# A change to a kernel

A Trainium2 kernel in Tile. Each change is traced through the code before it is run; then its result is given, and at the end why.

## The inputs

From the reference program:

~~~python
D_MODEL = 1024
BATCH = 1
SEQ = 512
DEPTH = 1
DEC_BATCH = 8
DEC_SEQ = 16
PAST_LEN = 512
CHUNK = 64
EPS = 1e-6
LRU_WIDTH = 512
LRU_BLOCKS = 8
LRU_BLOCK_DIM = LRU_WIDTH // LRU_BLOCKS
CONV_W = 4
LRU_C = 8.0
N_HEADS = 8
N_KV_HEADS = 2
HEAD_DIM = 64
GQ = N_HEADS // N_KV_HEADS
ATTN_WIDTH = N_HEADS * HEAD_DIM
KV_WIDTH = N_KV_HEADS * HEAD_DIM
WINDOW = 128
WINDOW_CHUNKS = WINDOW // CHUNK
MIX_WIDTH = LRU_WIDTH + ATTN_WIDTH
IN_WIDTH = 2 * LRU_WIDTH + ATTN_WIDTH + 2 * KV_WIDTH
PEER_HEADS = 8
N_KEYS = 128
N_EXPERTS = N_KEYS * N_KEYS
PEER_TOPK = 16
D_QUERY = 256
D_HALF = D_QUERY // 2
PEER_BLOCK = 128
kernel_name = "hymba_rglru_swa_sink_peer_stream_step"
~~~

The reference program's inputs, by name, type and shape:

~~~text
x_prompt: float32 [1, 512, 1024]
x_sample: float32 [8, 16, 1024]
cache_attn_k: float32 [1, 8, 128, 2, 64]
cache_attn_v: float32 [1, 8, 128, 2, 64]
state_conv: float32 [1, 8, 3, 512]
state_lru: float32 [1, 8, 512]
ln1_g: float32 [1, 1024]
w_in: float32 [1, 1024, 1792]
conv_w: float32 [1, 4, 512]
conv_b: float32 [1, 512]
lru_wa: float32 [1, 8, 64, 64]
lru_ba: float32 [1, 512]
lru_wi: float32 [1, 8, 64, 64]
lru_bi: float32 [1, 512]
lru_lambda: float32 [1, 512]
q_norm_g: float32 [1, 64]
k_norm_g: float32 [1, 64]
attn_sinks: float32 [1, 8]
g_lru_out: float32 [1, 512]
g_attn_out: float32 [1, 512]
w_out: float32 [1, 1024, 1024]
ln2_g: float32 [1, 1024]
peer_w_query: float32 [1, 1024, 2048]
peer_sub_keys1: float32 [1, 128, 128]
peer_sub_keys2: float32 [1, 128, 128]
peer_u: float32 [1, 16384, 1024]
peer_v: float32 [1, 16384, 1024]
~~~

## The kernel

This version passes the check below. Parts that the changes do not touch are left out, as marked.

~~~python
from contextlib import ExitStack
import concourse.bass as bass
import concourse.tile as tile
from concourse import mybir
from concourse._compat import with_exitstack
F32 = mybir.dt.float32
F32R = mybir.dt.float32r
F16 = mybir.dt.float16
I32 = mybir.dt.int32
U32 = mybir.dt.uint32
AF = mybir.ActivationFunctionType
ALU = mybir.AluOpType
AX = mybir.AxisListType
P = 128
D = 1024
KD = D // P
S = 512
NB, TS = 8, 16
T = S + NB * TS
NT = T // P
H2 = T // 2
EPS = 1e-6
LW = 512
CT = LW // P
SEG = TS + 3
UL = S + 3 + NB * SEG
XL = UL - 3
SB0 = S + 3
HD = 64
NH, PH, NK, TK = 8, 8, 128, 16
NE = NK * NK
ND = S // P
TG = 16
NCH = S // TG
OB = 8
JG = 8
# ... lines 37 to 42 stand in the diff
    nc = tc.nc
    V, A, G, PE = nc.vector, nc.scalar, nc.gpsimd, nc.tensor
    def open_pool(name, bufs=1, **kw):
        cm = tc.tile_pool(name=name, bufs=bufs, **kw)
        return cm.__enter__(), lambda: cm.__exit__(None, None, None)
    ctx.enter_context(tc.manual_schedule())
    const = ctx.enter_context(tc.tile_pool(name="const", bufs=1))
    stream = ctx.enter_context(tc.tile_pool(name="stream", bufs=2))
    sh = ctx.enter_context(tc.tile_pool(name="sh", bufs=1))
    big = ctx.enter_context(tc.tile_pool(name="big", bufs=1))
    pss, close_pss = open_pool("pss", 1, space=bass.MemoryType.PSUM)
    dram = ctx.enter_context(tc.tile_pool(name="dram", bufs=1, space=bass.MemoryType.DRAM))
    def wide():
        return pss.tile([P, 2, 512], F32, name="pa", tag="pa", bufs=2)
    def bank():
        return pss.tile([P, 512], F32, name="pb", tag="pb", bufs=4)
    def flat(ps):
        return ps.rearrange("p a b -> p (a b)")
    def load(name, shape):
        t = const.tile(shape, F32, name=name)
# ... lines 63 to 69 stand in the diff
    ones = const.tile([P, P], F32, name="ones")
    V.memset(ones, 1.0)
    mhalf = const.tile([P, 5 * 4], F32, name="mhalf")
    V.memset(mhalf, -0.5)
    def load_slab(src):
        raw = stream.tile([P, 2048], F32, name="raw", tag="raw")
        nc.sync.dma_start(raw if len(src.shape) == 2 else raw.rearrange("p (a b) -> p a b", a=2), src)
        return raw
    def high(raw):
        wh = stream.tile([P, 2048], F32R, name="wh", tag="wh")
        A.activation(wh, raw, AF.Copy)
        return wh
    def low(raw, wh, eng):
        wl = stream.tile([P, 2048], F32R, name="wl", tag="wl")
        eng.tensor_sub(wl, raw, wh.bitcast(F32))
        return wl
    def parts(raw, eng):
        wh = high(raw)
        return kc((wh, low(raw, wh, eng)))
    def kc(w, c=256):
        return [x.rearrange("p (k c) -> p k c", c=c) for x in w]
    def proj_T(ps, w, xh, xl, c, ks=range(KD)):
        wh, wl = w
        cs = slice(c * P, (c + 1) * P)
# ... lines 94 to 98 left out
    class Rstd:
        def __init__(self, wk, parts, n, ps=None):
            self.wk, self.parts, self.n, self.m = wk, parts, n, 0
            self.ps = bank() if ps is None else ps
        def square(self, src, on_pool=False):
            sq = self.wk.tile([P, UL], F32, name="sq", tag="sq", bufs=2)[:, :T]
            if on_pool:
                G.tensor_mul(sq, src, src)
            else:
                A.activation(sq, src, AF.Square)
            return sq
        def add(self, sq):
            for t in range(NT):
                PE.matmul(self.ps[:, t:t + 1], sq[:, t * P:(t + 1) * P], ones[:, 0:1],
                          start=(self.m == 0 and t == 0),
                          stop=(self.m == self.parts - 1 and t == NT - 1), skip_group_check=True)
            self.m += 1
        def rows(self):
            wk = self.wk
            v = wk.tile([P, NT], F32, name="rv", tag="rv", bufs=2)
            V.tensor_scalar(v, self.ps[:, :NT], 1.0 / self.n, EPS, op0=ALU.mult, op1=ALU.add)
            r = wk.tile([P, NT], F32, name="rr", tag="rr", bufs=2)
            G.tensor_tensor(r, v, mhalf[:, :NT], ALU.pow)
            return r
        def spread(self, r):
            wk = self.wk
            dg = wk.tile([P, NT, P], F32, name="dg", tag="t640", bufs=3)
            V.tensor_mul(dg, ident[:, None, :].to_broadcast([P, NT, P]),
                         r[:, :, None].to_broadcast([P, NT, P]))
            rb = wk.tile([P, T], F32, name="rb", tag="rb")
            for t0, t1 in ((0, 4), (4, 5)):
                pr = bank()[:, :(t1 - t0) * P]
# ... lines 131 to 146 stand in the diff
    kv_ps = [kv_ps[t // 2][:, t % 2, :256] for t in range(4)] + [bank()[:, :256]]
    def project_rows(w, k, t, ps):
        wh, wl = w
        ts_ = slice(t * P, (t + 1) * P)
        for n, (a, b) in enumerate(((xh, wh), (xl, wh), (xh, wl))):
            PE.matmul(ps, a[:, k, ts_], b[:, k, :],
                      start=(k == 0 and n == 0), stop=(k == KD - 1 and n == 2))
    w_kv = [stream.tile([P, 2048], dt, name=tag, tag=tag) for tag, dt in (("raw", F32), ("wh", F32R), ("wl", F32R))]
    sq = None
    for k in range(KD):
# ... lines 157 to 166 left out
                               op0=ALU.mult, op1=ALU.subtract)
        for t in range(NT):
            project_rows(kc(w_kv[1:]), k, t, kv_ps[t])
        if sq is not None:
# ... lines 171 to 184 stand in the diff
        bd = wk.tile([P, CT, P], F32, name=name)
        V.memset(bd, 0.0)
        gates.append(bd)
    qo = big.tile([P, KD, T], F32, name="qo", tag="acc")
    qT, oT = qo[:, 0:4, :], qo[:, 4:8, :]
    kT = wk.tile([P, 2, T], F32, name="kT")
    v_sb = wk.tile([P, NT, P], F32, name="v_sb")
    qkv, stats = {}, {}
    def heads_rows(c, t, ps):
        nh = 4 if c < 2 else 2
        if t == 0:
# ... lines 196 to 202 stand in the diff
        nh = 4 if c < 2 else 2
        raw, ss = qkv[c], stats[c]
        V.tensor_scalar(ss, ss, 1.0 / HD, EPS, op0=ALU.mult, op1=ALU.add)
        rq = wk.tile([P, NT, nh], F32, name="rq", tag="rq", bufs=2)
# ... lines 207 to 212 stand in the diff
            for t in range(t0, t1):
                PE.transpose(pt[:, (t - t0) * P:(t - t0 + 1) * P],
                             src[:, t, 2 * pair:2 * pair + 2, :].rearrange("p h d -> p (h d)"), ident)
# ... lines 216 to 222 stand in the diff
        for s in range(2):
            nc.sync.dma_start(bd[s * 64:(s + 1) * 64, :, s * 64:(s + 1) * 64], i[name][s])
    twice = wk.tile([P, NT, 4, HD], F32, name="twice", tag="twice")
# ... lines 226 to 246 stand in the diff
        rows = slice(b * TS, (b + 1) * TS)
        nc.sync.dma_start(o["nks"][b, P - TS:, :], kn[rows, 1].rearrange("p h d -> p (h d)"))
# ... lines 249 to 266 stand in the diff
    nsink_s = wk.tile([P, 1], F32, name="nsink_s")
    c8 = wk.tile([P, CT], F32, name="c8")
    nc8 = wk.tile([P, CT], F32, name="nc8")
# ... lines 270 to 274 left out
        A.activation(sp[0], sp[0], AF.Exp, scale=-1.0)
        V.tensor_scalar(sp[1], sp[0], 2.0, None, op0=ALU.add)
# ... lines 277 to 282 left out
        V.scalar_tensor_tensor(sp[3], sp[3], 1.0, sp[1], op0=ALU.add, op1=ALU.mult)
        V.tensor_scalar(sp[0], lam, -1.0, 0.0, op0=ALU.mult, op1=ALU.max)
        V.scalar_tensor_tensor(c8, sp[3], 2.0, sp[0], op0=ALU.mult, op1=ALU.add)
        V.tensor_scalar(c8, c8, 8.0, None, op0=ALU.mult)
        V.tensor_scalar(nc8, c8, -1.0, None, op0=ALU.mult)
        V.tensor_scalar(nsink, small["sinks"], -1.0, None, op0=ALU.mult)
# ... lines 289 to 293 left out
    hs, xcs, rg, lru = {}, {}, {}, {}
    X = slice(0, XL)
    def convolve(ct, ps):
# ... lines 297 to 309 left out
        for j in range(1, 4):
            V.scalar_tensor_tensor(xc[:, X], u[:, j:j + XL], cw[:, ct, j:j + 1], xc[:, X],
                                   op0=ALU.mult, op1=ALU.add)
# ... lines 313 to 329 stand in the diff
            G.tensor_mul(ig[:, X], ig[:, X], xcs[ct][:, X])
            A.activation(a[:, X], r[:, X], AF.Exp, scale=nc8[:, ct:ct + 1])
            A.activation(r[:, X], r[:, X], AF.Tanh, scale=c8[:, ct:ct + 1])
    def lru_weight(pair):
        for ct in pair:
            r, ig, a, q = rg[ct]
            V.tensor_mul(q[:, X], a[:, X], a[:, X])
            V.scalar_tensor_tensor(q[:, X], q[:, X], 1.0, r[:, X], op0=ALU.add, op1=ALU.mult)
    def lru_root(pair):
        for ct in pair:
            A.activation(rg[ct][3][:, X], rg[ct][3][:, X], AF.Sqrt)
    def lru_scan(pair):
        for ct in pair:
            r, ig, a, q = rg[ct]
# ... lines 344 to 356 stand in the diff
        V.tensor_mul(lg.rearrange("p (a b) -> p a b", a=2), ps[:, :, :H2],
                     rb1.rearrange("p (a b) -> p a b", a=2))
# ... lines 359 to 434 stand in the diff
        def __init__(self, hb):
            self.hb = hb
        def scores(self):
            self.pv = [bank()[:, :2 * KL].rearrange("p (b k) -> p b k", b=2) for _ in range(2)]
            for b4 in range(4):
                b = 4 * self.hb + b4
                own = slice(S + b * TS, S + (b + 1) * TS)
                for g in range(2):
                    for hp in range(2):
                        q = qs[rows2[hp], g, b].rearrange("p a t -> p (a t)")
                        r = slice((2 * g + hp) * 32, (2 * g + hp + 1) * 32)
# ... lines 446 to 645 stand in the diff
    for name in ("sk1", "sk2"):
        t = ta.tile([P, NK], F32, name=name)
        nc.sync.dma_start(t, i[name])
# ... lines 649 to 651 left out
    tq, close_tq = open_pool("tq")
# ... lines 653 to 674 left out
    U = {}
    def u_load(c):
        U[c] = [load_slab(i["u"][c]), None, None]
# ... lines 678 to 726 stand in the diff
        pieces.append((cost, pool, dve, pe, act))
    def select(t):
        d = {}
# ... lines 730 to 789 left out
            V.tensor_sub(tr[:, 3], d["pt"][:, 0], tr[:, 0])
# ... lines 791 to 798 left out
            def cols(m):
                return tr[:, m, t0:t0 + OB].rearrange("p (g t) -> p g t", t=4)[:, :, None, :] \
                    .to_broadcast([P, OB // 4, NK, 4])
# ... lines 802 to 830 left out
    matrix(0)
    select(2)
    matrix(1)
# ... lines 834 to 845 stand in the diff
                             in_offset=bass.IndirectOffsetOnAxis(ap=rowi[:, c:c + 1], axis=0))
    def consume(n):
        row = rows.pop(n)
        if n < NO // 2:
            V.scalar_tensor_tensor(row, row, 1.0, xrow, op0=ALU.mult, op1=ALU.mult,
                                   accum_out=dots[:, n:n + 1])
# ... lines 852 to 857 left out
    NS = NK // 2
# ... lines 859 to 873 left out
        n0, n1 = [min(NO, NO * (x - first) // (2 * NS - 2 - first)) for x in (c, c + 1)]
# ... lines 875 to 880 left out
    Pv = {}
    def v_load(c):
        Pv[c] = [load_slab(i["v"][2 * c:2 * c + 2].rearrange("j p d -> p j d")), None, None]
    p2 = None
    ga = {}
# ... lines 886 to 891 left out
                     pa.tile([P, JG, S], F32, name="at", tag=ta_))
        gt, at = ga[g]
# ... lines 894 to 896 left out
    W = {}
    def weigh(c):
        gt, at = ga[2 * c // JG]
# ... lines 900 to 911 left out
    act = {}
    pending = None
    for p in plan[0]:
# ... lines 915 to 921 stand in the diff
    for c in range(NS):
        if c + 2 < NS:
            u_load(c + 2)
# ... lines 925 to 929 left out
        act[c] = ap_.tile([P, 2, S], F32, name="act", tag="act")
        if pending:
            gelu_out(*pending)
# ... lines 933 to 939 stand in the diff
                u_block(c, n)
            if n == 0:
                for p in placing[:2]:
# ... lines 943 to 956 left out
        if p2 is None and c > 1 and not any(plan[c - 1:]):
            close_tb()
            close_ta()
            p2 = ctx.enter_context(tc.tile_pool(name="p2", bufs=1))
# ... lines 961 to 964 left out
    vps = ctx.enter_context(tc.tile_pool(name="vps", bufs=1, space=bass.MemoryType.PSUM))
    po = [vps.tile([P, 2, 512], F32, name=f"po{t}") for t in range(ND)]
# ... lines 967 to 978 left out
            res = p2.tile([P, ND, D], F32, name="res", tag="gt")
            nc.sync.dma_start(res, Hd.rearrange("t p d -> p t d"))
        wh, wl = W[c]
# ... lines 982 to 993 left out
        for hf in range(2):
# ... lines 995 to 1001 left out
def lay_out(x_prompt, x_sample, cache_attn_k, cache_attn_v, state_conv, state_lru, ln1_g, w_in,
# ... lines 1003 to 1006 left out
    def cols(a):
        return a.reshape(-1, P).T
    def slabs(w, p=P):
        n = w.shape[1] // 256
        return w.reshape(KD, P, n, 256).transpose(2, 1, 0, 3).reshape(n, P, KD * 256)
# ... lines 1012 to 1015 left out
    kcT = cache_attn_k[0].transpose(3, 0, 2, 1)
    sinks = attn_sinks[0]
    u = peer_u[0].reshape(NK, NK // 2, 2, KD, P).transpose(1, 4, 3, 2, 0)
# ... lines 1019 to 1027 stand in the diff
        "wi": lru_wi[0].reshape(CT, 2, HD, HD).transpose(1, 2, 0, 3),
        "st_conv": state_conv[0].reshape(NB, 3, CT, P).transpose(3, 2, 0, 1),
        "st_lru": state_lru[0].reshape(NB, CT, P).transpose(2, 1, 0),
        "gq": np.tile(q_norm_g[0], 2)[:, None], "gk": np.tile(k_norm_g[0], 2)[:, None],
        "gkb": np.tile(k_norm_g[0], (P, 1)), "sinks": np.tile(sinks, (P, 1)),
# ... lines 1033 to 1054 left out
    ncv = r["ncv"].transpose(2, 3, 1, 0).reshape(NB + 1, 3, LW)
    nlr = r["nlr"].transpose(2, 1, 0).reshape(NB + 1, LW)
# ... lines 1057 to 1062 left out
~~~

## The check

Each version is built for the chip and then run in the instruction-level simulator with its race detector on. The run must end, and the outputs must be finite and agree with the reference within bounds. A version can fail by a data race, a semaphore race, a deadlock, NaN or inf, wrong values, a read of memory that it has not written, or a refusal by the build. The simulator fills memory that was never written with NaN and refuses most reads of bytes that still belong to an earlier tile. Tile gives a tile its slot at its first write; tiles of one tag take their slots in the order in which the code first writes them, while other ready work may be reordered; a deadlock over slots is found when the kernel is built.

## Change 1, to the kernel above

~~~diff
--- before.py
+++ after.py
@@ -37,6 +37,7 @@
 NG = NK // JG
 RING = 7
 NEG = -3.0e38
+FAR = -2.0 ** 100
 GSC = 16384.0
 @with_exitstack
 def hybrid_layer(ctx: ExitStack, tc: tile.TileContext, i, o):
@@ -63,7 +64,7 @@
         nc.sync.dma_start(t, i[name])
         return t
     g1 = load("g1", [P, KD])
-    jp = const.tile([P, P], I32, name="jp")
+    jp = big.tile([P, P], I32, name="jp", tag="acc")
     G.iota(jp, pattern=[[1, P]], base=0, channel_multiplier=-1)
     ident = const.tile([P, P], F32, name="ident")
     V.tensor_scalar(ident, jp, 0.0, None, op0=ALU.is_equal)
@@ -131,16 +132,19 @@
                 PE.matmul(pr, ones, dg[:, t0:t1, :].rearrange("p a b -> p (a b)"), start=True, stop=True)
                 A.activation(rb[:, t0 * P:t1 * P], pr, AF.Copy)
             return rb
-    def norm_split(wk, src, g, rb, xh, xl, k):
-        xn = wk.tile([P, T], F32, name="xn", tag="t640", bufs=3)
-        V.scalar_tensor_tensor(xn, src, g, rb, op0=ALU.mult, op1=ALU.mult)
-        A.activation(xh[:, k, :], xn, AF.Copy)
-        (V, G)[k % 2].tensor_sub(xl[:, k, :], xn, xh[:, k, :].bitcast(F32))
-        return xn
     def parts_tile():
         return (sh.tile([P, KD, T], F32R, name="xh", tag="xh"),
                 sh.tile([P, KD, T], F32R, name="xl", tag="xl"))
     wk, close_wk = open_pool("wk")
+    mask_q = wk.tile([P, P], F32R, name="mask_q")
+    mask_k = wk.tile([P, 2 * P], F32R, name="mask_k")
+    for m in (mask_q, mask_k):
+        G.memset(m.bitcast(F32), 0.0)
+    for r in (0, 64):
+        G.memset(mask_q[r:r + 1, 0:64].bitcast(F32), 1.0)
+        G.memset(mask_k[r:r + 1, 192:256].bitcast(F32), FAR)
+        G.memset(mask_q[r + 32:r + 33, 64:128].bitcast(F32), 1.0)
+        G.memset(mask_k[r + 32:r + 33, 0:64].bitcast(F32), FAR)
     xh, xl = parts_tile()
     rs1 = Rstd(wk, KD, D)
     kv_ps = [wide(), wide()]
@@ -171,14 +175,27 @@
             rs1.add(sq)
         sq = rs1.square(x, on_pool=True)
     rs1.add(sq)
-    raw_q = [load_slab(i["w_qkv"][0])]
+    order = [i["w_qkv"][0], i["w_u"][0], i["w_u"][1], i["w_qkv"][1], i["w_gate"][0], i["w_gate"][1]] \
+        + [i["w_out"][n] for n in range(4)] + [i["w_query"][n] for n in range(PH)]
+    slab_raw, slabs = [], []
+    def fetch_slab():
+        n = len(slab_raw)
+        if n < len(order):
+            slab_raw.append(load_slab(order[n]))
+    def next_slab(eng):
+        raw = slab_raw[len(slabs)]
+        wh = high(raw)
+        slabs.append((wh, low(raw, wh, eng)))
+        fetch_slab()
+    fetch_slab()
     small = {}
     for name, shape in (("gk", [P, 1]), ("gq", [P, 1]), ("gkb", [P, HD]), ("conv_w", [P, CT, 4]),
                         ("conv_b", [P, CT]), ("lam", [P, CT]), ("st_conv", [P, CT, NB, 3]),
                         ("sinks", [P, NH]), ("sink_s", [P, 1]), ("lru_ba", [P, CT]), ("lru_bi", [P, CT]),
-                        ("st_lru", [P, CT, NB]), ("gl", [P, CT]), ("ga", [P, CT]), ("g2", [P, KD])):
+                        ("st_lru", [P, CT, NB]), ("gl", [P, CT]), ("ga", [P, CT])):
         small[name] = load(name, shape)
-    w_q = [parts(raw_q[0], V)]
+    fetch_slab()
+    next_slab(V)
     r1 = rs1.rows()
     gates = []
     for name in ("wa", "wi"):
@@ -196,7 +213,7 @@
             qkv[c] = wk.tile([P, NT, 4, HD], F32, name="qraw", tag="pT", bufs=2)
             stats[c] = wk.tile([P, NT, nh], F32, name="ss", tag="ss", bufs=2)
         A.activation(qkv[c][:, t].rearrange("p h d -> p (h d)"), ps, AF.Copy, scale=r1[:, t:t + 1])
-        sq = wk.tile([P, 4, HD], F32, name="qsq", tag="qsq", bufs=2)
+        sq = wk.tile([P, 4, HD], F32, name="qsq", tag="qsq")
         V.tensor_mul(sq[:, :nh], qkv[c][:, t, :nh], qkv[c][:, t, :nh])
         V.tensor_reduce(stats[c][:, t, :], sq[:, :nh], axis=AX.X, op=ALU.add)
     def heads_norm(c):
@@ -207,6 +224,11 @@
         G.tensor_tensor(rq, ss, mhalf[:, :NT * nh].rearrange("p (a b) -> p a b", a=NT), ALU.pow)
         V.tensor_mul(raw[:, :, :nh, :], raw[:, :, :nh, :],
                      rq[:, :, :, None].to_broadcast([P, NT, nh, HD]))
+    def project_heads(c, t, s):
+        ps = bank()[:, :256]
+        for k in range(KD):
+            project_rows(kc(slabs[s]), k, t, ps)
+        heads_rows(c, t, ps)
     def heads_turn(src, dst, scale, pair):
         for t0, t1 in ((0, 4), (4, 5)):
             pt = bank()[:, :(t1 - t0) * P]
@@ -216,7 +238,6 @@
             A.activation(dst[:, t0 * P:t1 * P], pt, AF.Copy, scale=scale)
     for t in range(NT):
         heads_rows(2, t, kv_ps[t])
-    raw_q.append(load_slab(i["w_qkv"][1]))
     heads_norm(2)
     G.tensor_copy(v_sb, qkv[2][:, :, 2:4, :].rearrange("p t h d -> p t (h d)"))
     for name, bd in zip(("wa", "wi"), gates):
@@ -226,21 +247,21 @@
     tw = twice.rearrange("p t (u s) d -> p t u s d", s=2)
     for s in range(2):
         V.tensor_copy(tw[:, :, :, s, :], qkv[2][:, :, 0:2, :])
-    kn = wk.tile([P, 2, 2, HD], F32, name="kn", tag="rb")
+    kn = wk.tile([P, 2, 2, HD], F32, name="kn", tag="sq", bufs=2)
     V.tensor_mul(kn, qkv[2][:, 3:5, 0:2, :], small["gkb"][:, None, None, :].to_broadcast([P, 2, 2, HD]))
     gqs = wk.tile([P, 1], F32, name="gqs")
     V.tensor_scalar(gqs, small["gq"], HD ** -0.5, None, op0=ALU.mult)
-    for t in range(NT):
-        ps = bank()[:, :256]
-        for k in range(KD):
-            project_rows(w_q[0], k, t, ps)
-        heads_rows(0, t, ps)
-        if t == 0:
-            w_q.append(parts(raw_q[1], G))
-    raw_u = [load_slab(i["w_u"][0])]
+    project_heads(0, 0, 0)
+    rb1 = rs1.spread(r1)
+    next_slab(G)
+    for t in range(1, NT):
+        project_heads(0, t, 0)
     heads_norm(0)
     for u in range(2):
         heads_turn(twice, kT[:, u], small["gk"], u)
+    vown = wk.tile([TS, NB, P], F32, name="vown", tag="twice")
+    for b in range(NB):
+        nc.sync.dma_start(vown[:, b, :], v_sb[b * TS:(b + 1) * TS, 4, :])
     nc.sync.dma_start(o["nkp"], kn[:, 0].rearrange("p h d -> p (h d)"))
     nc.sync.dma_start(o["nvp"], v_sb[:, 3, :])
     for b in range(NB):
@@ -249,18 +270,6 @@
         nc.sync.dma_start(o["nvs"][b, P - TS:, :], v_sb[rows, 4, :])
     for name in ("k", "v"):
         nc.sync.dma_start(o[f"n{name}s"][:, 0:P - TS, :], i[f"cache_{name}"][:, TS:, :])
-    for t in range(NT):
-        ps = bank()[:, :256]
-        for k in range(KD):
-            project_rows(w_q[1], k, t, ps)
-        heads_rows(1, t, ps)
-        if t == 0:
-            w_u = [parts(raw_u[0], G)]
-    raw_u.append(load_slab(i["w_u"][1]))
-    heads_norm(1)
-    for u in range(2):
-        heads_turn(qkv[0], qT[:, u], gqs, u)
-    rb1 = rs1.spread(r1)
     cst = wk.tile([P, CT, NB + 1, 3], F32, name="cst")
     lst = wk.tile([P, CT, NB + 1], F32, name="lst")
     nsink = wk.tile([P, NH], F32, name="nsink")
@@ -313,17 +322,17 @@
     def lru_gates(pair):
         r2 = wk.tile([P, 3, UL], F32, name="rg2", tag="kcT")
         q2 = wk.tile([P, UL], F32, name="q2", tag="vc")
-        r1_ = [wk.tile([P, UL], F32, name=n, tag=n) for n in ("r", "ig", "a")]
+        r1_ = wk.tile([P, 2, D], F32, name="rg1", tag="rg1").rearrange("p a b -> p (a b)")
         q1 = wk.tile([P, UL], F32, name="q", tag="t640", bufs=3)
-        rg[pair[0]] = (*r1_, q1)
+        rg[pair[0]] = (*[r1_[:, n * UL:(n + 1) * UL] for n in range(3)], q1)
         rg[pair[1]] = (*[r2[:, n] for n in range(3)], q2)
-        for ct in pair:
-            for n, (bd, bias) in enumerate(zip(gates, ("lru_ba", "lru_bi"))):
-                for hf in range(2):
-                    pg = bank()[:, :XL // 2]
-                    part = slice(hf * (XL // 2), (hf + 1) * (XL // 2))
-                    PE.matmul(pg, bd[:, ct, :], xcs[ct][:, part], start=True, stop=True)
-                    A.activation(rg[ct][n][:, part], pg, AF.Sigmoid, bias=small[bias][:, ct:ct + 1])
+        def gate(ct, n, hf):
+            pg = bank()[:, :XL // 2]
+            part = slice(hf * (XL // 2), (hf + 1) * (XL // 2))
+            PE.matmul(pg, gates[n][:, ct, :], xcs[ct][:, part], start=True, stop=True)
+            A.activation(rg[ct][n][:, part], pg, AF.Sigmoid,
+                         bias=small[("lru_ba", "lru_bi")[n]][:, ct:ct + 1])
+        return [lambda ct=ct, n=n, hf=hf: gate(ct, n, hf) for ct in pair for n in range(2) for hf in range(2)]
     def lru_decay(pair):
         for ct in pair:
             r, ig, a, q = rg[ct]
@@ -344,13 +353,18 @@
             V.tensor_mul(ig[:, X], ig[:, X], q[:, X])
             G.memset(heads_of(a), 0.0)
             G.tensor_copy(heads_of(ig), small["st_lru"][:, ct])
-            h = hs[ct] = wk.tile([P, UL], F32, name=f"h{ct}")
+            if ct == 0:
+                hs["all"] = wk.tile([P, CT, UL], F32, name="hall", tag="hall")
+            h = hs[ct] = hs["all"][:, ct]
             V.tensor_tensor_scan(h[:, X], a[:, X], ig[:, X], 0.0, ALU.mult, ALU.add)
             G.tensor_copy(lst[:, ct, 0:1], h[:, S - 1:S])
             G.tensor_copy(lst[:, ct, 1:], segs(h)[:, :, TS - 1])
-    def project(w, n):
+    def project(s, n, between=()):
         ps = wide()
-        proj_T(ps, w, xh, xl, n)
+        for k in range(KD):
+            proj_T(ps, kc(slabs[s]), xh, xl, n, (k,))
+            if k < len(between):
+                between[k]()
         return ps
     def gate_rows(ct, ps):
         lg = lru[ct] = wk.tile([P, UL], F32, name="lg", tag=("u", "xc")[ct % 2], bufs=2)[:, :T]
@@ -359,76 +373,58 @@
     def gated(ct):
         lg = lru[ct]
         A.activation(lg, lg, AF.Gelu_apprx_tanh)
+    def gated_state(ct):
+        lg = lru[ct]
         V.tensor_mul(lg[:, :S], lg[:, :S], hs[ct][:, :S])
         G.tensor_mul(lg[:, S:].rearrange("p (b s) -> p b s", s=TS),
                      lg[:, S:].rearrange("p (b s) -> p b s", s=TS), segs(hs[ct])[:, :, :TS])
     rows2 = (slice(0, 64), slice(64, 128))
     class Prompt:
-        def __init__(self, n):
-            self.n, self.k0 = n, max(0, n - 1)
+        def __init__(self, n, hh):
+            self.n, self.hh, self.k0 = n, hh, max(0, n - 1)
             self.nk = n - self.k0 + 1
-            self.own = (slice(0, 64), slice(0, 128)) if n == 0 else (slice(0, 192), slice(64, 256))
-            self.dead = (slice(64, 128), None) if n == 0 else (slice(192, 256), slice(0, 64))
         def scores(self):
-            n, nk, k0 = self.n, self.nk, self.k0
-            self.ps = []
-            for hh in range(2):
-                two = [bank().rearrange("p (b k) -> p b k", b=2) for _ in range(2)]
-                for h4 in range(4):
-                    hp = rows2[h4 % 2]
-                    PE.matmul(two[h4 % 2][:, h4 // 2, :nk * P],
-                              qT[hp, 2 * hh + h4 // 2, n * P:(n + 1) * P],
-                              kT[hp, hh, k0 * P:(k0 + nk) * P], start=True, stop=True)
-                self.ps.append(two)
-        def softmax(self):
-            nk = self.nk
-            self.p, mxs, ess, dens = [], [], [], []
-            for hh in range(2):
-                p = wk.tile([P, 4, 2 * P], F32, name="p", tag="p", bufs=2)
-                mx = wk.tile([P, 4], F32, name="mx", tag="mx", bufs=2)
-                hsl = slice(4 * hh, 4 * hh + 4)
-                mv = mx.rearrange("p (b a) -> p a b", a=2)
-                for r, c, d in zip(rows2, self.own, self.dead):
-                    if d is not None:
-                        G.memset(p[r, :, d], 0.0)
-                    for a in range(2):
-                        V.tensor_reduce(mv[r, a], self.ps[hh][a][r, :, c], axis=AX.X, op=ALU.max)
-                V.scalar_tensor_tensor(mx, mx, -1.0, nsink[:, hsl], op0=ALU.mult, op1=ALU.min)
-                es = wk.tile([P, 4], F32, name="es", tag="es", bufs=2)
-                V.tensor_add(es, mx, small["sinks"][:, hsl])
-                A.activation(es, es, AF.Exp)
-                den = wk.tile([P, 4], F32, name="den", tag="den", bufs=2)
-                for h4 in range(4):
-                    for r, c in zip(rows2, self.own):
-                        A.activation(p[r, h4, c], self.ps[hh][h4 % 2][r, h4 // 2, c], AF.Exp,
-                                     bias=mx[r, h4:h4 + 1], accum_out=den[r, h4:h4 + 1])
-                self.p.append(p)
-                ess.append(es)
-                dens.append(den)
-            for p, es, den in zip(self.p, ess, dens):
-                V.tensor_add(den, den, es)
-                V.reciprocal(den, den)
-                V.tensor_mul(p[:, :, :nk * P], p[:, :, :nk * P], den[:, :, None].to_broadcast([P, 4, nk * P]))
+            n, nk, k0, hh = self.n, self.nk, self.k0, self.hh
+            self.ps = [bank().rearrange("p (b k) -> p b k", b=2)[:, :, :nk * P] for _ in range(2)]
+            for a, hp in enumerate(rows2):
+                for b in range(2):
+                    PE.matmul(self.ps[a][:, b], mask_q[hp], mask_k[hp, (2 - nk) * P:], start=True, stop=False)
+                    PE.matmul(self.ps[a][:, b], qT[hp, 2 * hh + b, n * P:(n + 1) * P],
+                              kT[hp, hh, k0 * P:(k0 + nk) * P], start=False, stop=True)
+            mx = wk.tile([P, 4], F32, name="mx", tag="mx", bufs=2)
+            mv = mx.rearrange("p (b a) -> p a b", a=2)
+            for a in range(2):
+                V.tensor_reduce(mv[:, a], self.ps[a], axis=AX.X, op=ALU.max)
+            hsl = slice(4 * hh, 4 * hh + 4)
+            V.scalar_tensor_tensor(mx, mx, -1.0, nsink[:, hsl], op0=ALU.mult, op1=ALU.min)
+            es = self.es = wk.tile([P, 4], F32, name="es", tag="es", bufs=2)
+            V.tensor_add(es, mx, small["sinks"][:, hsl])
+            p = self.p = wk.tile([P, 4, 2 * P], F32, name="p", tag="p", bufs=2)
+            den = self.den = wk.tile([P, 4], F32, name="den", tag="den", bufs=2)
+            for h4 in range(4):
+                A.activation(p[:, h4, :nk * P], self.ps[h4 % 2][:, h4 // 2], AF.Exp,
+                             bias=mx[:, h4:h4 + 1], accum_out=den[:, h4:h4 + 1])
+            A.activation(es, es, AF.Exp)
+        def divide(self):
+            nk, p, den = self.nk, self.p, self.den
+            V.tensor_add(den, den, self.es)
+            V.reciprocal(den, den)
+            V.tensor_mul(p[:, :, :nk * P], p[:, :, :nk * P], den[:, :, None].to_broadcast([P, 4, nk * P]))
         def values(self):
-            n, nk, k0 = self.n, self.nk, self.k0
-            po = wide()
-            pTs = []
-            for hh in range(2):
-                pT = wk.tile([P, 4, 2, P], F32, name="pT", tag="pT", bufs=2)
-                for h2 in range(2):
-                    pt = bank().rearrange("p (h k q) -> p h k q", h=2, k=2)
-                    for a in range(2):
-                        for kt in range(nk):
-                            PE.transpose(pt[:, a, kt, :], self.p[hh][:, 2 * h2 + a, kt * P:(kt + 1) * P], ident)
-                    A.activation(pT[:, 2 * h2:2 * h2 + 2, :nk, :], pt[:, :, :nk, :], AF.Copy)
-                pTs.append(pT)
-            for hh in range(2):
-                for h4 in range(4):
+            n, nk, k0, hh = self.n, self.nk, self.k0, self.hh
+            pT = wk.tile([P, 4, 2, P], F32, name="pT", tag="pT", bufs=2)
+            for h2 in range(2):
+                pt = bank().rearrange("p (h k q) -> p h k q", h=2, k=2)
+                for a in range(2):
                     for kt in range(nk):
-                        PE.matmul(po[rows2[h4 % 2], 0, (2 * hh + h4 // 2) * P:(2 * hh + h4 // 2 + 1) * P],
-                                  v_sb[:, k0 + kt, hh * HD:(hh + 1) * HD], pTs[hh][:, h4, kt, :],
-                                  start=(kt == 0), stop=(kt == nk - 1))
-            A.activation(oT[:, :, n * P:(n + 1) * P], po[:, 0, :].rearrange("p (a q) -> p a q", a=4), AF.Copy)
+                        PE.transpose(pt[:, a, kt, :], self.p[:, 2 * h2 + a, kt * P:(kt + 1) * P], ident)
+                A.activation(pT[:, 2 * h2:2 * h2 + 2, :nk, :], pt[:, :, :nk, :], AF.Copy)
+            po = bank()[:, :2 * P].rearrange("p (b q) -> p b q", b=2)
+            for h4 in range(4):
+                for kt in range(nk):
+                    PE.matmul(po[rows2[h4 % 2], h4 // 2], v_sb[:, k0 + kt, hh * HD:(hh + 1) * HD],
+                              pT[:, h4, kt, :], start=(kt == 0), stop=(kt == nk - 1))
+            A.activation(oT[:, 2 * hh:2 * hh + 2, n * P:(n + 1) * P], po, AF.Copy)
     KL = P + TS
     qs = wk.tile([P, 2, NB, 2, TS], F32, name="qs")
     class Samples:
@@ -446,200 +442,279 @@
                         pv = self.pv[b4 // 2][r, b4 % 2]
                         PE.matmul(pv[:, 0:P], q, kcT[rows2[hp], b, g, :], start=True, stop=True)
                         PE.matmul(pv[:, P:KL], q, kT[rows2[hp], g, own], start=True, stop=True)
-        def softmax(self):
             mx = wk.tile([P, 4], F32, name="mxs", tag="mxs", bufs=2)
             for a in range(2):
                 V.tensor_reduce(mx[:, 2 * a:2 * a + 2], self.pv[a], axis=AX.X, op=ALU.max)
             V.tensor_scalar(mx, mx, -1.0, nsink_s, op0=ALU.mult, op1=ALU.min)
-            es = wk.tile([P, 4], F32, name="ess", tag="ess", bufs=2)
+            es = self.es = wk.tile([P, 4], F32, name="ess", tag="ess", bufs=2)
             A.activation(es, mx, AF.Exp, bias=small["sink_s"])
-            den = wk.tile([P, 4], F32, name="dens", tag="dens", bufs=2)
+            den = self.den = wk.tile([P, 4], F32, name="dens", tag="dens", bufs=2)
             pw = self.pw = wk.tile([P, 4, KL], F32, name="psm", tag="p", bufs=2)
             for b4 in range(4):
                 A.activation(pw[:, b4, :], self.pv[b4 // 2][:, b4 % 2, :], AF.Exp, bias=mx[:, b4:b4 + 1],
                              accum_out=den[:, b4:b4 + 1])
-            V.tensor_add(den, den, es)
+        def divide(self):
+            den, pw = self.den, self.pw
+            V.tensor_add(den, den, self.es)
             V.reciprocal(den, den)
             V.tensor_mul(pw, pw, den[:, :, None].to_broadcast([P, 4, KL]))
-        def values(self, pov):
+        def values(self):
             pT = wk.tile([P, 2, 4, P], F32, name="pTs", tag="pT", bufs=2)
             for m, (n, cols) in enumerate(((P, slice(0, P)), (TS, slice(P, KL)))):
                 pt = bank()
                 for b4 in range(4):
                     PE.transpose(pt[:n, b4 * P:(b4 + 1) * P], self.pw[:, b4, cols], ident)
                 A.activation(pT[:n, m].rearrange("p a b -> p (a b)"), pt[:n], AF.Copy)
+            po = bank()[:, :4 * 4 * TS]
+            pov = po.rearrange("p (a b t) -> p a b t", a=4, b=4)
             for b4 in range(4):
                 b = 4 * self.hb + b4
                 for g in range(2):
                     gd = slice(g * HD, (g + 1) * HD)
                     for hp in range(2):
                         c = slice((2 * g + hp) * 32, (2 * g + hp + 1) * 32)
-                        out = pov[rows2[hp], 2 * g:2 * g + 2, b, :]
+                        out = pov[rows2[hp], 2 * g:2 * g + 2, b4, :]
                         PE.matmul(out, vc[:, b, gd], pT[:, 0, b4, c].rearrange("p (a t) -> p a t", a=2),
                                   start=True, stop=False)
                         PE.matmul(out, vown[:, b, gd], pT[:TS, 1, b4, c].rearrange("p (a t) -> p a t", a=2),
                                   start=False, stop=True)
+            c0 = S + self.hb * 4 * TS
+            A.activation(oT[:, :, c0:c0 + 4 * TS], po.rearrange("p (a q) -> p a q", a=4), AF.Copy)
+    rows_x, rv_a, rv_h = {}, *[wk.tile([P, NT], F32, name=n) for n in ("rv_a", "rv_h")]
+    ra, rh = [wk.tile([P, NT], F32, name=n) for n in ("ra", "rh")]
+    def row_tiles(tag, ts_):
+        shape = [P, D] if len(ts_) == 1 else [P, 2, D]
+        tl = wk.tile(shape, F32, name="rows", tag=tag)
+        for n, t in enumerate(ts_):
+            rows_x[t] = tl if len(ts_) == 1 else tl[:, n]
+            nc.sync.dma_start(rows_x[t], i["x_rows"][t])
+    def split_to(k, src, g, cs):
+        A.activation(ch[:, k, cs], src, AF.Copy, scale=g)
+        V.scalar_tensor_tensor(cl[:, k, cs], src, g, ch[:, k, cs].bitcast(F32),
+                               op0=ALU.mult, op1=ALU.subtract)
+    def rsqrt(dst, v, ps, t, n):
+        V.tensor_scalar(v[:, t], ps, 1.0 / n, EPS, op0=ALU.mult, op1=ALU.add)
+        G.tensor_tensor(dst[:, t], v[:, t], mhalf[:, t], ALU.pow)
+    def attn_square(t):
+        sq = wk.tile([P, UL], F32, name="sq", tag="sq", bufs=2)[:, :LW].rearrange("p (k c) -> p k c", k=CT)
+        A.activation(sq, oT[:, :, t * P:(t + 1) * P], AF.Square)
+        return sq
+    def attn_sum(t, sq):
+        ps = bank()[:, 0:1]
+        for k in range(CT):
+            PE.matmul(ps, sq[:, k], ones[:, 0:1], start=(k == 0), stop=(k == CT - 1))
+        rsqrt(ra, rv_a, ps, slice(t, t + 1), LW)
+    def merge(s, t, k0):
+        ps = bank()
+        wh, wl = kc(slabs[s], 512)
+        ts_ = slice(t * P, (t + 1) * P)
+        for k in range(CT):
+            for n, (a, b) in enumerate(((ch, wh), (cl, wh), (ch, wl))):
+                PE.matmul(ps, a[:, k0 + k, ts_], b[:, k, :], start=(k == 0 and n == 0),
+                          stop=(k == CT - 1 and n == 2))
+        return ps
+    def merge_lru(hf, t):
+        ps = merge(L0 + hf, t, 0)
+        x = rows_x[t][:, hf * 512:(hf + 1) * 512]
+        V.scalar_tensor_tensor(x, ps, rl[:, t:t + 1], x, op0=ALU.mult, op1=ALU.add)
+    def merge_attn(hf, t):
+        ps = merge(A0 + hf, t, CT)
+        cs = slice(hf * 512, (hf + 1) * 512)
+        V.scalar_tensor_tensor(h_rows[:, t, cs], ps, ra[:, t:t + 1], rows_x[t][:, cs], op0=ALU.mult, op1=ALU.add)
     A01, A23 = (0, 1), (2, 3)
-    pu = project(w_u[0], 0)
+    U0, U1, Q1, G0, G1, L0, _, A0 = range(1, 9)
+    pr = [[Prompt(n, hh) for n in range(S // P)] for hh in range(2)]
+    sm = [Samples(0), Samples(1)]
     decay()
-    convolve(0, pu)
+    pu0 = project(U0, 0)
+    next_slab(G)
+    for u in range(2):
+        heads_turn(qkv[0], qT[:, u], gqs, u)
+    a = pr[0][0]
+    a.scores()
+    convolve(0, pu0)
+    pu1 = project(U0, 1)
+    a.divide()
+    a.values()
+    a = pr[0][1]
+    a.scores()
+    convolve(1, pu1)
+    pu2 = project(U1, 0)
+    next_slab(G)
+    a.divide()
+    a.values()
+    a = pr[0][2]
+    a.scores()
+    convolve(2, pu2)
+    pu3 = project(U1, 1, lru_gates(A01))
+    a.divide()
+    a.values()
+    next_slab(G)
+    a = pr[0][3]
+    a.scores()
+    convolve(3, pu3)
+    lru_decay(A01)
+    for t in range(NT):
+        project_heads(1, t, Q1)
+        if t == 0:
+            a.divide()
+            lru_weight(A01)
+        if t == 2:
+            lru_root(A01)
+    heads_norm(1)
+    a.values()
+    lru_scan(A01)
+    next_slab(G)
+    pg = project(G0, 0)
     for u in range(2):
         heads_turn(qkv[1], qT[:, 2 + u], gqs, u)
     for g in range(2):
         G.tensor_copy(qs[:, g].rearrange("p b a t -> p a b t"),
                       qT[:, 2 * g:2 * g + 2, S:].rearrange("p a (b t) -> p a b t", t=TS))
-    pu = project(w_u[0], 1)
-    w_u.append(parts(raw_u[1], G))
-    raw_g = [load_slab(i["w_gate"][0])]
-    convolve(1, pu)
-    pu = project(w_u[1], 0)
-    convolve(2, pu)
-    lru_gates(A01)
-    lru_decay(A01)
-    lru_weight(A01)
-    pu = project(w_u[1], 1)
-    convolve(3, pu)
-    w_g = [parts(raw_g[0], G)]
-    raw_g.append(load_slab(i["w_gate"][1]))
-    pr = [Prompt(n) for n in range(S // P)]
-    pr[0].scores()
-    pr[0].softmax()
-    lru_root(A01)
-    pg0 = project(w_g[0], 0)
-    lru_scan(A01)
-    lru_gates(A23)
+    a = pr[1][0]
+    a.scores()
+    gate_rows(0, pg)
+    pg = project(G0, 1, lru_gates(A23))
     lru_decay(A23)
-    pr[0].values()
-    gate_rows(0, pg0)
+    a.divide()
+    a.values()
+    sq0 = attn_square(0)
     lru_weight(A23)
-    pr[1].scores()
-    pr[1].softmax()
+    next_slab(G)
+    a = pr[1][1]
+    a.scores()
+    gate_rows(1, pg)
+    attn_sum(0, sq0)
+    pg = project(G1, 0)
     lru_root(A23)
-    w_g.append(parts(raw_g[1], G))
-    raw_o = [load_slab(i["w_out"][0])]
-    pg1 = project(w_g[0], 1)
     lru_scan(A23)
-    gate_rows(1, pg1)
-    pr[1].values()
-    nc.sync.dma_start(o["ncv"], cst)
-    nc.sync.dma_start(o["nlr"], lst)
+    row_tiles("rg1", (0, 1))
     kcT = wk.tile([P, NB, 2, P], F32, name="kcT", tag="kcT")
     nc.sync.dma_start(kcT, i["kcT"])
     vc = wk.tile([P, NB, P], F32, name="vc", tag="vc")
     nc.sync.dma_start(vc, i["vc"])
-    vown = wk.tile([TS, NB, P], F32, name="vown", tag="twice")
-    for b in range(NB):
-        nc.sync.dma_start(vown[:, b, :], v_sb[b * TS:(b + 1) * TS, 4, :])
-    for n in (2, 3):
-        pr[n].scores()
-        pr[n].softmax()
-        ps = project(w_g[1], n - 2)
-        if n == 2:
-            w_o = [parts(raw_o[0], G)]
-        gate_rows(n, ps)
-        pr[n].values()
-        raw_o.append(load_slab(i["w_out"][n - 1])) if n == 2 else None
+    a.divide()
+    a.values()
+    sq1 = attn_square(1)
+    a = pr[1][2]
+    a.scores()
+    gate_rows(2, pg)
+    attn_sum(1, sq1)
+    pg = project(G1, 1)
+    for ct in range(3):
+        gated(ct)
+    for ct in range(3):
+        gated_state(ct)
+    a.divide()
+    a.values()
     ch, cl = parts_tile()
-    sm = [Samples(0), Samples(1)]
+    gate_rows(3, pg)
+    for ct in range(3):
+        split_to(ct, lru[ct], small["gl"][:, ct:ct + 1], slice(0, T))
+    gated(3)
+    gated_state(3)
+    split_to(3, lru[3], small["gl"][:, 3:4], slice(0, T))
+    next_slab(G)
+    row_tiles("hall", (2, 3))
+    a = pr[1][3]
+    a.scores()
+    rs = Rstd(wk, CT, LW)
     for ct in range(CT):
-        gated(ct)
+        rs.add(rs.square(lru[ct]))
+    rl = rs.rows()
+    for t in range(3):
+        merge_lru(0, t)
+    sq2 = attn_square(2)
+    a.divide()
+    a.values()
+    attn_sum(2, sq2)
+    sq3 = attn_square(3)
     sm[0].scores()
-    rs = Rstd(wk, CT, LW)
-    sqs = []
-    for ct in range(CT):
-        if ct >= 2:
-            rs.add(sqs.pop(0))
-        sqs.append(rs.square(lru[ct]))
-    sm[0].softmax()
-    for sq in sqs:
-        rs.add(sq)
-    r = rs.rows()
-    rb = rs.spread(r)
+    attn_sum(3, sq3)
+    merge_lru(0, 3)
+    sm[0].divide()
     sm[1].scores()
+    row_tiles("kT", (4,))
+    merge_lru(0, 4)
+    next_slab(G)
     for k in range(CT):
-        norm_split(wk, lru[k], small["gl"][:, k:k + 1], rb, ch, cl, k)
-    sm[1].softmax()
-    d_ps = [wide(), wide()]
-    po = bank()
-    pov = po.rearrange("p (a b t) -> p a b t", a=4, b=NB)
-    proj_T(d_ps[0], w_o[0], ch, cl, 0, range(4))
-    sm[0].values(pov)
-    proj_T(d_ps[1], w_o[0], ch, cl, 1, range(4))
-    sm[1].values(pov)
-    w_o.append(parts(raw_o[1], G))
-    A.activation(oT[:, :, S:], po.rearrange("p (a q) -> p a q", a=4), AF.Copy)
-    rs = Rstd(wk, CT, LW)
+        split_to(CT + k, oT[:, k, :S], small["ga"][:, k:k + 1], slice(0, S))
+    sm[0].values()
+    merge_lru(1, 0)
+    merge_lru(1, 1)
+    sm[1].divide()
+    sm[1].values()
+    sq4 = attn_square(4)
+    merge_lru(1, 2)
+    merge_lru(1, 3)
+    attn_sum(4, sq4)
     for k in range(CT):
-        rs.add(rs.square(oT[:, k, :]))
-    rb = rs.spread(rs.rows())
-    for k in range(CT):
-        norm_split(wk, oT[:, k, :], small["ga"][:, k:k + 1], rb, ch, cl, 4 + k)
-    close_wk()
-    hp_, close_hp = open_pool("hp", side="right")
-    hT = hp_.tile([P, KD, T], F32, name="hT")
-    for d in range(2):
-        nc.sync.dma_start(hT[:, d, :], i["xT"][:, d, :])
-    sp_ = ctx.enter_context(tc.tile_pool(name="own", bufs=1))
-    own_y = sp_.tile([P, D], F32, name="own_y")
-    xrow = sp_.tile([P, D], F32, name="xrow")
+        split_to(CT + k, oT[:, k, S:], small["ga"][:, k:k + 1], slice(S, T))
+    g2b = wk.tile([P, D], F32, name="g2b", tag="twice")
+    nc.sync.dma_start(g2b, i["g2b"])
+    nc.sync.dma_start(o["ncv"], cst)
+    nc.sync.dma_start(o["nlr"], lst)
+    merge_lru(1, 4)
+    next_slab(G)
+    h_rows = big.tile([P, NT, D], F32, name="h_rows", tag="acc")
     Hd = dram.tile([ND, P, D], F32, name="Hd")
-    n1, close_n1 = open_pool("n1")
-    rs = Rstd(n1, KD, D)
-    for k in range(4, 8):
-        for n in range(2):
-            proj_T(d_ps[n], w_o[0], ch, cl, n, (k,))
-    sq = None
-    for d in range(KD):
-        c, n = d // 2, d % 2
-        if n == 0 and c < 3:
-            for e in (d + 2, d + 3):
-                nc.sync.dma_start(hT[:, e, :], i["xT"][:, e, :])
-            if c < 2:
-                raw_o.append(load_slab(i["w_out"][c + 2]))
-        if c:
-            ps = wide()
-            proj_T(ps, w_o[c], ch, cl, n)
-        else:
-            ps = d_ps[n]
-        if sq is not None:
-            rs.add(sq)
-        V.tensor_add(hT[:, d].rearrange("p (a b) -> p a b", a=2), ps[:, :, :H2],
-                     hT[:, d].rearrange("p (a b) -> p a b", a=2))
-        sq = rs.square(hT[:, d, :])
-        if n == 0 and 0 < c < 3:
-            w_o.append(parts(raw_o[c + 1], G))
-    raw_w = [load_slab(i["w_query"][0]), load_slab(i["w_query"][1])]
-    w_w = [parts(raw_w[0], G)]
-    rs.add(sq)
-    def residual(t, pool):
-        res = own_y if t == ND else pool.tile([P, D], F32, name="res", tag="res", bufs=2)
+    Xd = dram.tile([P, D], F32, name="Xd")
+    ssq = wk.tile([P, NT], F32, name="ssq")
+    xn = {}
+    def mean_square(t):
+        xn[t] = wk.tile([P, D], F32, name="xn", tag=("p", "pT")[t % 2], bufs=2)
+        A.activation(xn[t], h_rows[:, t], AF.Square, accum_out=ssq[:, t:t + 1])
+        rsqrt(rh, rv_h, ssq[:, t:t + 1], slice(t, t + 1), D)
+    def scaled(t):
+        V.scalar_tensor_tensor(xn[t], h_rows[:, t], rh[:, t:t + 1], g2b, op0=ALU.mult, op1=ALU.mult)
+    def turn_rows(t):
+        ts_ = slice(t * P, (t + 1) * P)
         for hf in range(2):
-            pt = bank()
+            pt = bank().rearrange("p (k c) -> p k c", k=4)
             for k in range(4):
-                PE.transpose(pt[:, k * P:(k + 1) * P], hT[:, 4 * hf + k, t * P:(t + 1) * P], ident)
-            A.activation(res[:, hf * 512:(hf + 1) * 512], pt, AF.Copy)
-        if t < ND:
-            nc.scalar.dma_start(Hd[t], res)
-    r = rs.rows()
-    residual(0, n1)
-    residual(1, n1)
-    rb = rs.spread(r)
+                PE.transpose(pt[:, k], xn[t][:, (4 * hf + k) * P:(4 * hf + k + 1) * P], ident)
+            A.activation(xh[:, 4 * hf:4 * hf + 4, ts_], pt, AF.Copy)
+            V.tensor_sub(xl[:, 4 * hf:4 * hf + 4, ts_], pt, xh[:, 4 * hf:4 * hf + 4, ts_].bitcast(F32))
+    for t in range(NT):
+        merge_attn(0, t)
+    next_slab(G)
+    for t in range(ND):
+        merge_attn(1, t)
+        nc.sync.dma_start(Hd[t], h_rows[:, t])
+        if t:
+            scaled(t - 1)
+        mean_square(t)
+    merge_attn(1, 4)
     xh, xl = parts_tile()
     two = [wide(), wide()]
-    for k in range(KD):
-        xn = norm_split(n1, hT[:, k, :], small["g2"][:, k:k + 1], rb, xh, xl, k)
-        for n in range(2):
-            proj_T(two[n], w_w[0], xh, xl, n, (k,))
-        if k % 4 == 0:
-            pt = bank()
-        PE.transpose(pt[:, k % 4 * P:(k % 4 + 1) * P], xn[:, S:], ident)
-        if k % 4 == 3:
-            A.activation(xrow[:, (k - 3) * P:(k + 1) * P], pt, AF.Copy)
-    close_n1()
+    def query_half(n, hf):
+        wh, wl = kc(slabs[A0 + 2])
+        for k in range(KD):
+            for m, (a, b) in enumerate(((wh, xh), (wh, xl), (wl, xh))):
+                PE.matmul(two[n][:, hf, :H2], a[:, k, n * P:(n + 1) * P], b[:, k, hf * H2:(hf + 1) * H2],
+                          start=(k == 0 and m == 0), stop=(k == KD - 1 and m == 2))
+    turn_rows(0)
+    turn_rows(1)
+    scaled(3)
+    turn_rows(2)
+    query_half(0, 0)
+    turn_rows(3)
+    mean_square(4)
+    scaled(4)
+    nc.sync.dma_start(Xd, xn[ND])
+    query_half(1, 0)
+    turn_rows(4)
+    for n in range(2):
+        query_half(n, 1)
+    close_wk()
+    sp_ = ctx.enter_context(tc.tile_pool(name="own", bufs=1))
+    own_y = h_rows[:, ND]
+    xrow = sp_.tile([P, D], F32, name="xrow")
+    nc.sync.dma_start(xrow, Xd)
     slots = sp_.tile([P, PH * TK], F32, name="slots")
     dots = sp_.tile([P, PH * TK], F32, name="dots")
     rowi = sp_.tile([P, PH * TK], I32, name="rowi")
-    ring2 = sp_.tile([P, RING - NT, D], F32, name="ring2")
+    ring2 = sp_.tile([P, RING - ND, D], F32, name="ring2")
     ap_ = ctx.enter_context(tc.tile_pool(name="ap", bufs=2))
     ta, close_ta = open_pool("ta")
     sk = []
@@ -678,49 +753,44 @@
     def put(table, c, eng):
         table[c][1] = high(table[c][0])
         table[c][2] = low(table[c][0], table[c][1], eng)
-    w_w.append(parts(raw_w[1], G))
+    Q0 = A0 + 2
+    next_slab(G)
     query_out(0, two[0])
     query_out(1, two[1])
     for u in range(2, 2 * PH):
         c, n = u // 2, u % 2
-        if n == 0:
-            if c + 1 < PH:
-                raw_w.append(load_slab(i["w_query"][c + 1]))
-            else:
-                u_load(0)
+        if n == 0 and c + 1 == PH:
+            u_load(0)
         ps = wide()
-        proj_T(ps, w_w[c], xh, xl, n)
+        proj_T(ps, kc(slabs[Q0 + c]), xh, xl, n)
         query_keys(u - 2)
         if n == 0:
             if c + 1 < PH:
-                w_w.append(parts(raw_w[c + 1], G))
+                next_slab(G)
             else:
                 put(U, 0, G)
                 u_load(1)
         query_out(u, ps)
-        if 2 <= u <= 4:
-            residual(u, tq)
-    close_hp()
     u_ps = {}
     def u_block(c, n):
-        if n == 0:
-            u_ps[c] = wide()
+        u_ps[c, n] = wide()[:, 0]
         wh, wl = kc(U[c][1:])
         for k in range(KD):
             for m, (a, b) in enumerate(((wh, xh), (wh, xl), (wl, xh))):
-                PE.matmul(u_ps[c][:, n], a[:, k, n * P:(n + 1) * P], b[:, k, :S],
+                PE.matmul(u_ps[c, n], a[:, k, n * P:(n + 1) * P], b[:, k, :S],
                           start=(k == 0 and m == 0), stop=(k == KD - 1 and m == 2))
     query_keys(2 * PH - 2)
     u_block(0, 0)
     query_keys(2 * PH - 1)
+    put(U, 1, G)
+    iof = ta.tile([P, TK], F32, name="iof")
+    G.iota(iof, pattern=[[1, TK]], base=0, channel_multiplier=0, allow_small_or_imprecise_dtypes=True)
+    io4 = ta.tile([P, NK, 4], F16, name="io4")
+    G.iota(io4, pattern=[[1, NK], [0, 4]], base=0, channel_multiplier=0, allow_small_or_imprecise_dtypes=True)
     close_tq()
     Gd = dram.tile([NG, P, NCH, JG, TG], F32, name="Gd")
     Ad = [dram.tile([P, JG, S], F32, name=f"Ad{n}", tag=f"Ad{n}") for n in range(NG)]
     tb, close_tb = open_pool("tb")
-    iof = tb.tile([P, TK], F32, name="iof")
-    G.iota(iof, pattern=[[1, TK]], base=0, channel_multiplier=0, allow_small_or_imprecise_dtypes=True)
-    io4 = tb.tile([P, NK, 4], F16, name="io4")
-    G.iota(io4, pattern=[[1, NK], [0, 4]], base=0, channel_multiplier=0, allow_small_or_imprecise_dtypes=True)
     pieces = []
     keep = {}
     def piece(cost, dve, pool=None, pe=None, act=None):
@@ -834,12 +904,11 @@
     select(3)
     matrix(2)
     matrix(3)
-    ring = big.tile([P, NT, D], F32, name="ring", tag="acc")
     NO = 2 * PH * TK
     rows = {}
     def fetch(n):
         r = n % RING
-        rows[n] = ring[:, r] if r < NT else ring2[:, r - NT]
+        rows[n] = h_rows[:, r] if r < ND else ring2[:, r - ND]
         table = i["u_rows" if n < NO // 2 else "v"].rearrange("j p d -> (j p) d")
         c = n % (NO // 2)
         G.indirect_dma_start(out=rows[n], out_offset=None, in_=table,
@@ -915,7 +984,7 @@
         if p[1]:
             p[1]()
     def gelu_out(c, n):
-        A.activation(act[c][:, n], u_ps[c][:, n], AF.Gelu_apprx_tanh)
+        A.activation(act[c][:, n], u_ps[c, n], AF.Gelu_apprx_tanh)
         if n == 1:
             jj = 2 * c % JG
             nc.scalar.dma_start(Ad[2 * c // JG][:, jj:jj + 2, :], act[c])
@@ -933,7 +1002,8 @@
         if c == NS - 1:
             weigh(0)
         own_work(c)
-        put(*((U, c + 1) if c + 1 < NS else (Pv, 0)), G)
+        if c:
+            put(*((U, c + 1) if c + 1 < NS else (Pv, 0)), G)
         placing = [p for p in (plan[c - 1] if c else []) if p[3]]
         for n in range(2):
             if c or n:
@@ -1019,9 +1089,9 @@
     rows = [a[0].reshape(NK, NK, D).transpose(1, 0, 2) for a in (peer_u, peer_v)]
     m = {
         "xT": x.T.reshape(KD, P, T).transpose(1, 0, 2),
-        "g1": cols(ln1_g[0]), "g2": cols(ln2_g[0]),
+        "g1": cols(ln1_g[0]), "g2b": np.tile(ln2_g[0], (P, 1)), "x_rows": x.reshape(NT, P, D),
         "w_u": slabs(w[:, :LW]), "w_gate": slabs(w[:, LW:2 * LW]), "w_qkv": slabs(w[:, 2 * LW:]),
-        "w_out": slabs(w_out[0]), "w_query": slabs(peer_w_query[0]),
+        "w_out": w_out[0].reshape(2, CT, P, 2, 512).transpose(0, 3, 2, 1, 4).reshape(4, P, 2048), "w_query": slabs(peer_w_query[0]),
         "conv_w": conv_w[0].reshape(4, CT, P).transpose(2, 1, 0), "conv_b": cols(conv_b[0]),
         "lru_ba": cols(lru_ba[0]), "lru_bi": cols(lru_bi[0]), "lam": cols(lru_lambda[0]),
         "wa": lru_wa[0].reshape(CT, 2, HD, HD).transpose(1, 2, 0, 3),
~~~

### Trace

1. The hunks in order.
   - `FAR` is added.
   - `jp` moves to `big` tag `acc`.
   - `norm_split` goes; F32R `mask_q` and `mask_k` come.
   - Slab fetching is queued through `order`, `fetch_slab` and `next_slab` (stream tags raw, wh, wl, two slots each).
   - `qsq` drops to one slot, and `kn` moves to tag `sq`.
   - `vown` and `rb1` are made earlier.
   - `rg1` packs three gate rows, and `hall` packs the scans.
   - Attention is split per `hh`, with masks added by matmul.
   - Row-major merges (`merge_lru`, `merge_attn`) replace the transposed output projection.
   - `h_rows` takes `acc` and later serves as ring and `own_y`.
   - `u_ps` becomes one wide tile per half. `put(U, 1, G)`, `iof` and `io4` move.
   - `lay_out` reshapes `w_out` and adds `g2b` and `x_rows`.

2. Mask values. Row 0 of `mask_q` is 1 on queries 0-63, and row 0 of `mask_k` is FAR on keys 192-255. Row 32 is 1 on queries 64-127, paired with FAR on keys 0-63. Rows 64 and 96 repeat this for the second head half. The old dead slices were the same: 192:256 and 0:64. For n=0, `mask_k[hp, (2 - nk) * P:]` is columns 128:256, so keys 64-127 are dead for the first 64 queries, as before. A dead score is about -1.27e30, whose Exp is 0, and each row keeps live keys. No NaN follows.

3. Are the mask matmuls legal? Every element is cleared by `G.memset(m.bitcast(F32), 0.0)` before the single rows are set, and those start at partitions 0, 32, 64 and 96. Contraction is 64 rows. `ps[0]` and `ps[1]` are separate banks, so the two row tiles never share one. The group is `start=True, stop=False`, then `start=False, stop=True`, back to back for each b. By the Trainium skill's PSUM page, a later `first_mm` clears bits and not data, so the finished b=0 half stands. An F32R matmul reads bytes written through an F32 view. The values 1, 0 and -2^100 are exact in any rounding; whether a builder check objects to the view is not shown.

4. Slab rotation. `U0..A0 = range(1, 9)` gives U0=1, U1=2, Q1=3, G0=4, G1=5, L0=6, A0=8, and query starts at 10; this matches `order`. Slab n+2 takes slab n's slot. Slab 3 is made after `project(U0, 1)`, and slab 4 after `project(U1, 1)`. Slab 5 follows `project_heads(1, ...)`, slab 6 follows G0, and slab 7 follows G1. Slab 8 follows `merge_lru(0, 4)`, 9 follows `merge_lru(1, 4)`, 10 follows `merge_attn(0, 4)`, and 11 follows `query_half`. In the loop, c=1 makes 12 after slab 10's readers and c=6 makes 17. `fetch_slab` stops at 18. U0 and U1 then follow, and `if c:` skips the put already done for U1. Each new first write comes after the old tile's last read.

5. Tag `acc`: `jp` is read by `ident` before `qo` is written. The last reads of `qo` are `attn_square(4)` and the `split_to` calls on `oT`, before `merge_attn(0, 0)` writes `h_rows`. Ring rows 0-3 are gathered after the `Hd[t]` stores and `scaled`. `ring2` has RING - ND = 3 rows for r = 4..6. `own_y = h_rows[:, 4]` holds the residual that `residual(4)` used to copy. This closes.

6. Shared wk tags.
   - `rg1`: 3*667 = 2001 of 2048 elements. The A23 tile starts after `lru_scan(A01)`, and `row_tiles("rg1", ...)` after `lru_scan(A23)`.
   - `kcT` and `vc` are loaded after that scan too.
   - `hall` is reused after `gated_state(3)`, and `kT` after `sm[1].scores()`.
   - `twice` goes to `vown` after both `heads_turn` calls, and to `g2b` after `sm[1].values()`.
   - `pT`: `qkv[1]` and the pr[0][3] tile occupy the two slots, pr[0][2]'s tile being already read.
   - `xn`: 0 and 2 are in `p`, 1 and 3 in `pT`; `xn[4]` comes after `turn_rows(0)`.

7. Does `convolve(3)` before `lru_decay(A01)` starve an xc slot? The `u` and `xc` allocations are in lines left out. The old code already ran `convolve(2)` before the A01 gates. The `lg` tiles reuse `u` and `xc` after the decay of their pair. The printed lines show no cycle.

8. Space during wk, in bytes with 32-byte rounding. Stream 49152, sh 40960 and big 20480 make 110592. Const is about 2336.
   The large wk tags are: masks 1536, sq 5376, t640 8064, rb 2560, gates 4096, kT 5120, v_sb 2560, pT 10240, qsq 1024, twice 5120, rg1 8192, kcT 8192, vc 4096, hall 10688, u and xc about 10752, p 8192 and qs 2048. That is 97856; small tiles add about 1950.
   The total is near 212700 against about 208 KiB. It is tight but inside on this count. The hidden tiles leave a little doubt. The trimmed `qsq` and `jp` fit such a budget.

9. PSUM slots. `scores` emits its own max and Exp, so its banks are free before the next phase. `attn_sum`, `merge` and `turn_rows` read their bank at once. `lru_gates` pieces run between k steps of a wide tile and need one bank each. `query_half` uses separate banks of `two` for hf 0 and 1. Half 0 (tokens 0-319) comes after `turn_rows(2)`, and half 1 after `turn_rows(4)`. For `u_ps`, three consecutive halves rotate over two wide slots, with `gelu_out(*pending)` ahead of the next c.

10. Values. `merge` sums unnormalised `gl * lru`, and `rl` scales each token row in `scalar_tensor_tensor`; a per-token rms factor commutes with the projection. `w_out` reshaped as (mix half, column half, P, CT, 512) gives index 2*half + hf, matching L0+hf and A0+hf. `attn_square(t)` follows the values of both heads for that t. In `Samples`, `pov` uses b4 and the copy lands at S + 64*hb. `xrow` takes `xn[4]` through `Xd` after g2b, as before.

11. Engine rules. `rsqrt` reads PSUM on Vector and gives G only SBUF. `turn_rows` has one PSUM input in `tensor_sub`, and its xh operand orders Vector behind ScalarE on that bank. Masked memsets on G are in SBUF.

12. No fault follows from the printed lines. The riskiest new access is `h_rows` taking the bytes of `qo` and then serving as gather ring; it is closed by the `oT` splits before `merge_attn(0, 0)` and by the tracked reads of `h_rows` in the `Hd[t]` stores. Remaining doubt lies in the space margin and the F32R view at build. The forecast is a pass.

Verdict before the run: it passes the check (chance of passing: 77 in 100).

### Result

The version passed the check.

## Why change 1 passed

A near version deadlocked:

~~~text
DeadlockException: Deadlock detected!
Tile xn_2432 (needed by I-2433, InstActivation from kernel.py::668) is waiting for a slot of tag 'p' of pool 'wk' (bufs=2); all of that tag's slots are held by xn_2392, xn_2412.
Tile pb_2475 (needed by I-2476, InstMatmult from kernel.py::677) is waiting for a slot of tag 'pb' (without tag= or offset=, a tile's tag is its name) of pool 'pss' (bufs=4); all of that tag's slots are held by pb_2436, pb_2454, pb_2461, pb_2468.
If the tiles on a line above must be live at the same time, raise bufs= for their tag or give some of them another tag.
  line 1120, in kernel: with tile.TileContext(nc) as tc:
~~~

From that version to this one (the hunks that bear on the fault; 3 others are left out):

~~~diff
--- before.py
+++ after.py
@@ -665,5 +663,5 @@
     xn = {}
     def mean_square(t):
-        xn[t] = wk.tile([P, D], F32, name="xn", tag="p", bufs=2)
+        xn[t] = wk.tile([P, D], F32, name="xn", tag=("p", "pT")[t % 2], bufs=2)
         A.activation(xn[t], h_rows[:, t], AF.Square, accum_out=ssq[:, t:t + 1])
         rsqrt(rh, rv_h, ssq[:, t:t + 1], slice(t, t + 1), D)
~~~

The place that could most easily have broken is the `xn` rows. `mean_square(0)` to `mean_square(3)` all come before `turn_rows(0)`, the first reader that can free a row, so four rows must be live in code order. `tag=("p", "pT")[t % 2], bufs=2` gives them two slots in each tag. Only `mean_square(4)` needs a slot that an earlier row held, and it follows `turn_rows(0)`, the last reader of `xn[0]`.

The near version put all five in tag `p`. The message shows `xn_2432` waiting on `xn_2392` and `xn_2412`. Counting by the ids (20 per trip) makes these likely `xn[3]`, `xn[1]` and `xn[2]`, with `xn[0]` already freed by its transposes. `pb_2475` is then likely the second bank of `turn_rows(1)`, which must read `xn[1]` before its slot is free. Its four banks likely belong to `merge_attn(1, 4)`, `turn_rows(0)` (two) and `turn_rows(1)`. Their evacuations likely sit behind the waiting Square `I-2433` and the `rsqrt` after it on ScalarE and Vector, which closes the cycle. The deciding rules are two: slots given at first write in code order, which is stated in the check, and `tc.manual_schedule()`, under which each engine issues its instructions in the order written, so the evacuations cannot pass the waiting write; the message shows a first write, `I-2433`, waiting for its slot. The other three hunks differ too, but nothing in the message names them.

On a chip. No chip run of this version is shown, and a pass in the simulator leaves that open.

The trace in hindsight. The deciding step is 6, in its clause "0 and 2 are in `p`, 1 and 3 in `pT`; `xn[4]` comes after `turn_rows(0)`". That is the true closure, but given in passing: it does not count the four rows live before the first `turn_rows`, nor the ScalarE order. Step 12 ranks `h_rows` over `qo` as riskiest, while the near failure lay in the `xn` tags. Recounted, step 8's 110592 and 97856 hold, and so do 2001 in step 6 and the slab numbers in step 4. Step 7 rests on left-out lines, and step 8 partly on unseen tiles. The result settles the space margin and the F32R view at build.

To carry over. When row tiles are produced in a loop before their first consumer, count how many are live against the tag's slots, and check whether the consumers' PSUM evacuations queue on the same engine behind the write that waits for a slot.
